# A change to a kernel

A Trainium2 kernel in raw Bass. Each change is traced through the code before it is run; then its result is given, and at the end why.

## The inputs

From the reference program:

~~~python
D_MODEL = 1024
BATCH = 1
SEQ = 256
DEPTH = 1
DEC_BATCH = 8
DEC_SEQ = 4
PAST_LEN = 1024
PAGE_SIZE = 128
M_HEADS = 4
M_DH = D_MODEL // 8
M_WIDTH = M_HEADS * M_DH
M_CHUNK = 64
A_HEADS = 8
A_KV = 2
A_HPG = A_HEADS // A_KV
A_DH = 64
A_WIDTH = A_HEADS * A_DH
CMP_STRIDE = 16
CMP_LEN = 2 * CMP_STRIDE
SEL_LEN = 64
N_SEL = 16
WINDOW = 512
Q_BLOCK = 128
SEL_Q_BLOCK = 64
ROPE_THETA = 500000.0
ROT_DIM = A_DH // 4
ATT_SCALE = A_DH ** -0.5
N_EXPERTS = 32
TOP_K = 4
D_EXPERT = D_MODEL
SWIGLU_LIMIT = 7.0
SWIGLU_ALPHA = 1.702
MOE_BLOCK = 128
EPS = 1e-6
IN_SIZES = (M_WIDTH, M_WIDTH, M_WIDTH, M_WIDTH, M_HEADS, M_HEADS, A_WIDTH, 6 * A_KV * A_DH, 3 * A_HEADS, D_MODEL, D_MODEL)
N_IN = 4 * M_WIDTH + 2 * M_HEADS + A_WIDTH + 6 * A_KV * A_DH + 3 * A_HEADS + 2 * D_MODEL
F_GATE_OFF = 4 * M_WIDTH + M_HEADS
kernel_name = 'hybrid_mlstm_nsa_moe_adaln_step'
~~~

The reference program's inputs, by name, type and shape:

~~~text
x_prompt: float32 [1, 256, 1024]
x_sample: float32 [8, 4, 1024]
cache_nsa_kv: float32 [1, 80, 128, 4, 2, 64]
state_win_kv: float32 [1, 8, 512, 2, 2, 64]
state_mlstm_C: float32 [1, 8, 4, 128, 128]
state_mlstm_n: float32 [1, 8, 4, 128]
state_mlstm_m: float32 [1, 8, 4]
page_table: int32 [8, 8]
c_prompt: float32 [1, 1024]
c_sample: float32 [8, 1024]
w_ada: float32 [1, 1024, 6144]
b_ada: float32 [1, 6144]
g_mix: float32 [1, 1024]
g_ffn: float32 [1, 1024]
w_in: float32 [1, 1024, 5408]
b_in: float32 [1, 5408]
q_norm_g: float32 [1, 64]
k_norm_g: float32 [1, 3, 64]
cmp_pe_k: float32 [1, 32, 64]
cmp_pe_v: float32 [1, 32, 64]
cmp_w_k: float32 [1, 32, 64, 64]
cmp_w_v: float32 [1, 32, 64, 64]
w_up_m: float32 [1, 512, 1024]
w_up_a: float32 [1, 512, 1024]
w_out: float32 [1, 1024, 1024]
w_router: float32 [1, 1024, 32]
b_router: float32 [1, 32]
w_gu: float32 [1, 32, 1024, 2048]
b_gu: float32 [1, 32, 2048]
w_dn: float32 [1, 32, 1024, 1024]
b_dn: float32 [1, 32, 1024]
~~~

## The kernel

This version passes the check below. Parts that the changes do not touch are left out, as marked.

~~~python
import numpy as np
import concourse.bass as bass
from concourse import mybir
from contextlib import ExitStack
F32 = mybir.dt.float32
BF16 = mybir.dt.bfloat16
I32 = mybir.dt.int32
U32 = mybir.dt.uint32
ALU = mybir.AluOpType
ACT = mybir.ActivationFunctionType
AX = mybir.AxisListType
P = 128
D = 1024
SEQ = 256
DB, DT = 8, 4
NTOK = SEQ + DB * DT
TILES = [(0, 128), (128, 128), (256, 32)]
# ... lines 18 to 25 left out
NEXP, TOPK = 32, 4
CAP = 64
OVER = (NTOK * TOPK + NEXP * (CAP - 1)) // CAP - NEXP
# ... lines 29 to 40 left out
def constants():
# ... lines 42 to 52 left out
    ang[:NTOK] = pos[:, None] * inv[None, :]
# ... lines 54 to 76 left out
    combo, j, tt = i // 32, (i % 32) // DT, i % DT
# ... lines 78 to 96 left out
    t["slot"] = np.tile(np.concatenate([np.arange(1, CAP + 1)] * 2), (P, 1))
# ... lines 98 to 110 left out
        self.eng, self.own, self.sem, self.count = eng, own, sem, {}
# ... lines 112 to 116 left out
def program(nc, a, outs):
# ... lines 118 to 122 left out
    with ctx:
# ... lines 124 to 126 left out
        def sem(name):
            if name not in names:
                names[name] = ctx.enter_context(nc.semaphore(name))
            return names[name]
        mod_dram = nc.dram_tensor("mod_rows", [1 + DB * DT, 6 * D], F32).ap()
# ... lines 132 to 157 left out
        hT = take(8, NTOK)
        qT = take(HPG, NTOK)
        qrT = take(HPG, NTOK)
        kselT = take(NTOK)
        kwinT = take(NTOK)
        oT = take(4, NTOK)
        hmT = take(MH, NTOK)
# ... lines 165 to 168 left out
        mq = take(8, NTOK)
# ... lines 170 to 192 left out
        def barrier(eng, who):
            n = barriers[who] = barriers.get(who, 0) + 1
            eng.drain().then_inc(sem("stage_left"), 1)
            eng.wait_ge(sem("stage_left"), 5 * n)
# ... lines 197 to 207 left out
        def chunk_of(tag):
            kind, n = tag[0:2]
            if kind == "ada":
                rows = slice(tag[2] * 512, tag[2] * 512 + 512)
# ... lines 212 to 222 left out
        chunk_at = {c[0]: n for n, c in enumerate(chunks)}
# ... lines 224 to 240 left out
        gi, gf, gb, ga_, gM, gnd, gml = (take(NTOK) for _ in range(7))
        gtmp = take(NTOK)
# ... lines 243 to 245 left out
        moT = take(MH, NTOK)
# ... lines 247 to 303 left out
        gffn = arena[:, mq.offset + 4 * NTOK:mq.offset + 4 * NTOK + D]
        at[0] = ARENA - 16 * NTOK
        gT = take(16, NTOK)
        mod = arena[:, gT.offset:gT.offset + 4 * D]
        KEPT = ARENA - 16 * NTOK - 348
# ... lines 309 to 315 left out
        assert at[0] <= ARENA - 16 * NTOK, at[0]
# ... lines 317 to 363 left out
        def bc(v, n):
            return v.partition_broadcast(n)
# ... lines 366 to 369 left out
        small = [(rows85[0:8, :], cols_of(0, 8)), (rows85[8:12, :], cols_of(1536, 4)),
# ... lines 371 to 376 left out
                 (gffn[0:9, :], bc(A["g_ffn"][0], 9)),
                 (mod[0:9, :], bc(A["b_ada"][0][2 * D:], 9))]
        row_bias = [(rowbias[:, 0:512], bc(b_in[1024:1536], P)), (rowbias[:, 512:ZN], bc(b_in[2048:3360], P))]
        further = [(C[:, NEAR:], A["tables"][:, NEAR:])]
        for kind, name in enumerate(("cmp_w_k", "cmp_w_v")):
# ... lines 382 to 391 left out
        merged = gT[:, 0:8, :]
        at[0] = BASE
        squares = take(D)
        h2 = take(3, D)
        scale2 = take(2, D)
        shift2 = take(2, D)
# ... lines 398 to 403 stand in the diff
        at[0] = w2.offset
        gate1 = take(2, D)
        assert at[0] <= BASE
        at[0] = 5 * WORDS
        bparts = take(3, D, dt=BF16)
        assert at[0] <= oT.offset
        mixed = arena[:, 38400 - 512:38400]
        assert h2T.offset + 8 * NTOK <= 38400 - 512
# ... lines 412 to 437 left out
        at[0] = gT.offset + 8 * NTOK
# ... lines 439 to 447 left out
        xT = take(8, CAP)
        gbuf = take(512)
        sgb = take(512)
        ub = take(512)
        assert at[0] <= h2.offset, at[0]
        at[0] = after_small
        actT = take(4, 2 * CAP)
        yb = take(512)
        oh = take(3, CAP)
        goh = take(3, 2 * CAP)
        GT = take(NTOK)
        bsel_gu = take(CAP, dt=BF16)
        bsel_dn = take(CAP, dt=BF16)
        ohb = take(3, CAP, dt=BF16)
# ... lines 462 to 464 left out
        assert at[0] <= gT.offset + 8 * NTOK
# ... lines 466 to 469 left out
        rests = [squares, arena[:, gbuf.offset:gbuf.offset + D], x[:, 2, :]]
        sample_mid = ub.bitcast(BF16)
        cb = arena[:, scale2.offset:scale2.offset + D].rearrange("p (a b) -> p a b", a=2)
        fin = arena[:, scale2.offset:scale2.offset + 3 * D].rearrange("p (a b) -> p a b", a=3)
        ROUNDS_OVER = -(-NTOK // CAP) - 1
        def ebank(k):
            return (bank_v + bank_s)[k]
        block = ctx.enter_context(nc.Block())
        def pe_late(pe, mm, tr, col_chunk, used):
            w = weights(pe, ("up_a", 0))
            for m in range(8):
                b = fill(pe, "v", ("up_a", m))
                for t in range(4):
                    last = mm(b[:, 0:NTOK], w[:, t, m * P:(m + 1) * P], oT[:, t, :], t == 0, t == 3)
# ... lines 484 to 498 left out
            def turn_rows(k, half):
# ... lines 500 to 503 left out
                for j in range(4):
                    last = tr(b[:, j * n:(j + 1) * n], h2[0:n, i, (4 * half + j) * P:(4 * half + j + 1) * P])
# ... lines 506 to 547 left out
            def beside(bank, half):
                return ebank(bank)[half * CAP:(half + 1) * CAP, :]
            def first_gather():
                pe.wait_ge(sem("spread_ready"), 1)
                for i, (o, n) in enumerate(TILES):
# ... lines 553 to 555 left out
            def gather(count):
                pe.wait_ge(sem("spread_ready"), count)
                pe.wait_ge(sem("parts_ready"), 3)
                for i, parts in enumerate((first_parts, second_parts)):
# ... lines 560 to 565 left out
            def turn(bank, rows, per):
                for j in range(4):
                    c = j // per * per * P + j % per
                    last = tr(ebank(bank)[:, j * P:(j + 1) * P], rows[:, c:c + (P - 1) * per + 1:per])
                return last
            def combine(bank, i):
                o, n = TILES[i]
                if i == 2:
                    for p0, half, c0 in SAMPLE_QUARTERS:
                        hp = slice(half * CAP, (half + 1) * CAP)
                        last = mm(ebank(bank)[p0:p0 + 32, 0:256], GT[hp, o:o + n], yb[hp, c0:c0 + 256], True, True)
                    return last
                for half in range(2):
                    hp = slice(half * CAP, (half + 1) * CAP)
                    last = mm(ebank(bank + half)[0:n, :], GT[hp, o:o + n], yb[hp, :], True, True)
                return last
            def pe_block(e):
# ... lines 583 to 600 left out
                pe.wait_ge(sem("y_drained"), e + 1)
# ... lines 602 to 605 left out
                pe.wait_ge(sem("spread_turned"), e + 1)
                pe.wait_ge(sem("sum_drained"), 3 * e + 1)
                pe.sem_inc(sem("sum_seen"), 1)
                combine(2, 2).then_inc(sem("sum_filled"), 1)
                pe.wait_ge(sem("act_ready"), e + 1)
                turn(6, ub, 4).then_inc(sem("act_turning"), 1)
                pe.wait_ge(sem("rows_copied"), e + 2)
# ... lines 613 to 618 stand in the diff
                        for half in range(2):
                            last = mm(beside(4, half), actT[:, j, c * CAP:(c + 1) * CAP], w[:, j, half * 512:half * 512 + 512],
                                      False, c == 1 and j == 3)
                        if c == 0 and j % 2:
                            i = j // 2
# ... lines 624 to 633 stand in the diff
            for i, (o, n) in enumerate(TILES):
                last = mm(b[:, 0:NEXP], K("ones", n), picked[0:n, i, :], i == 0, i == 2)
# ... lines 636 to 645 stand in the diff
                between(done)
                turn(r, 1)
                between(done)
                compress(r, 0)
                compress(r, 1)
                norm(r)
# ... lines 652 to 671 left out
                    between(r)
                    between(r)
        def blocks(eng, body, first=0):
            with eng.Fori(first, NEXP) as e:
                body(e)
            n = eng.value_load(over_n[0:1, 0:1], min_val=0, max_val=OVER)
# ... lines 678 to 683 stand in the diff
                v(ve.memset(t_.rearrange("p a b -> p (a b)"), 0.0))
            for m in range(8):
                b = got(("up_a", m))
                tt(gT[:, 8 + m, :], b[:, 0:NTOK], gT[:, 8 + m, :], mul, VD)
                tt(merged[:, m, :], gT[:, m, :], gT[:, 8 + m, :], add, "merged_ready")
            def bias_part(k):
# ... lines 690 to 695 left out
            def residual(i, half):
                o, n = TILES[i]
                hs = slice(half * 512, half * 512 + 512)
                b = got(("mix", half, i))
                if i < 2:
                    tt(mixed[0:n, :], b[0:n, :], gate1[0:n, 0, hs], mul, VD)
# ... lines 702 to 705 left out
                tt(x[0:n, i, hs], x[0:n, i, hs], mixed[0:n, :], add, "x_mixed")
                tt(h2[0:n, i, hs], x[0:n, i, hs], scale2[0:n, i // 2, hs], mul)
            def rows2(k):
# ... lines 709 to 712 left out
                for half in range(2):
                    hs = slice(half * 512, (half + 1) * 512)
                    stt(h2[0:n, i, hs], h2[0:n, i, hs], ss2[0:n, i:i + 1], shift2[0:n, i // 2, hs], mul, add, "h2_rows")
# ... lines 716 to 743 left out
            for p0, half, c0 in SAMPLE_QUARTERS:
                copy(xq[p0:p0 + 32, :], x[0:32, 2, half * 512 + c0:half * 512 + c0 + 256])
            for t_ in (yb, GT, ohx):
# ... lines 747 to 758 left out
            for i, (o, n) in enumerate(TILES):
                ts(ss2[0:n, i:i + 1], m8[0:n, i, 0:1], -1.0, mul, name="top_negated")
            placed(2)
            def spread_rows(dst, e):
                return ve.tensor_tensor(dst, K("slot", P, 0, CAP).unsqueeze(1).to_broadcast([P, 3, CAP]),
                                        slot_of_tok[:, :, bass.ds(e, 1)].to_broadcast([P, 3, CAP]), ALU.is_equal)
            def gated_rows(e):
                for i in range(3):
                    last = ve.scalar_tensor_tensor(out=goh[:, i, :], in0=K("slot"), scalar=slot_of_tok[:, i, bass.ds(e, 1)],
                                                   in1=gate_of_tok[:, i, bass.ds(e, 1)].to_broadcast([P, 2 * CAP]),
# ... lines 769 to 775 left out
            for name in ("gu_drained", "y_drained", "sum_drained"):
                ve.nop().then_inc(sem(name), 1)
            def select(dst, e):
                return ve.tensor_scalar(dst[0:96, :], ohx[0:96, bass.ds(e, 1)].to_broadcast([96, CAP]), 1.0, None, mul)
# ... lines 780 to 783 left out
            for i, (o, n) in enumerate(TILES):
                tt(EL[0:n, i, :], EL[0:n, i, :], picked[0:n, i, :], mul)
            red(ssa[:, 0:3], EL, add)
            for i, (o, n) in enumerate(TILES):
                recip(ssa[0:n, i:i + 1], ssa[0:n, i:i + 1])
                ts(G0[0:n, i, :], EL[0:n, i, :], ssa[0:n, i:i + 1], mul)
            v(gated_rows(0), "gated_ready")
            o3 = lambda t_: t_.rearrange("p (b e) -> p b e", b=OVER)
            full = [P, OVER, NEXP]
            def over_blocks():
                ts(ov, cnt, float(CAP), ALU.is_gt)
                for j in range(2, ROUNDS_OVER + 1):
                    ts(ovs, cnt, float(CAP * j), ALU.is_gt)
# ... lines 797 to 805 left out
            def over_experts():
# ... lines 807 to 813 left out
                ts(rnd64, rnd64, float(CAP), mul, float(CAP), add)
# ... lines 815 to 821 left out
            for i, (o, n) in enumerate(TILES):
# ... lines 823 to 825 left out
            for i, (o, n) in enumerate(TILES):
# ... lines 827 to 832 left out
            def ve_block(e):
                ve.wait_ge(sem("gate_filled"), e + 1)
                ve.tensor_scalar(gbuf, ebank(0)[:, :], 7.0, None, mn).then_inc(sem("g_ready"), 1)
# ... lines 836 to 839 left out
                ve.tensor_scalar(ub, ebank(1)[:, :], 7.0, -7.0, mn, mx).then_inc(sem("gu_drained"), 1)
                ve.wait_ge(sem("gu_product"), e + 1)
                ve.wait_ge(sem("gu_drained"), e + 2)
                ve.scalar_tensor_tensor(out=ub, in0=ub, scalar=1.0, in1=sgb, op0=add, op1=mul).then_inc(sem("act_ready"), 1)
# ... lines 844 to 846 left out
                for k, i in enumerate(ORDER):
                    o, n = TILES[i]
                    ve.wait_ge(sem("sum_filled"), 3 * e + k + 1)
                    if i == 2:
                        ve.tensor_tensor(cb[:, 0, 0:256], ebank(2)[:, 0:256], gate2q, mul).then_inc(sem("sum_drained"), 1)
                        ve.wait_ge(sem("sum_drained"), 3 * e + k + 2)
                        ve.tensor_tensor(xq, xq, cb[:, 0, 0:256], add).then_inc(sem("sum_added"), 1)
                        ve.wait_ge(sem("sum_added"), 3 * e + k + 1)
                        continue
                    for half in range(2):
                        ins = ve.tensor_tensor(cb[0:n, half, :], ebank(2 + half)[0:n, :], gate2[0:n, i // 2, half * 512:half * 512 + 512], mul)
                    ins.then_inc(sem("sum_drained"), 1)
                    ve.wait_ge(sem("sum_drained"), 3 * e + k + 2)
                    for half in range(2):
                        hs = slice(half * 512, half * 512 + 512)
                        ins = ve.tensor_tensor(x[0:n, i, hs], x[0:n, i, hs], cb[0:n, half, :], add)
                    ins.then_inc(sem("sum_added"), 1)
                    ve.wait_ge(sem("sum_added"), 3 * e + k + 1)
                ve.wait_ge(sem("dn_filled"), 2 * e + 1)
# ... lines 866 to 872 stand in the diff
            over_experts()
# ... lines 874 to 890 stand in the diff
            def rms2(k):
                i = ORDER[k]
                n = TILES[i][1]
                if k < 2:
                    se.wait_ge(sem("x_mixed"), k + 3)
                    act(squares[0:n, :], x[0:n, i, :], ACT.Square, accum_out=ss2[0:n, i:i + 1])
                    act(ss2[0:n, i:i + 1], ss2[0:n, i:i + 1], ACT.Sqrt, "rms", bias=K("eps", n), scale=1.0 / D)
                    return
                se.wait_ge(sem("x_mixed"), 2 * k + 1)
                act(squares[0:n, 0:512], x[0:n, i, 0:512], ACT.Square, accum_out=ssa[0:n, 3:4])
                act(ssa[0:n, 3:4], ssa[0:n, 3:4], ACT.Identity, bias=K("eps", n), scale=1.0 / D)
                se.wait_ge(sem("x_mixed"), 2 * k + 2)
                act(squares[0:n, 512:], x[0:n, i, 512:], ACT.Square, accum_out=ss2[0:n, i:i + 1])
                act(ss2[0:n, i:i + 1], ss2[0:n, i:i + 1], ACT.Sqrt, "rms", bias=ssa[0:n, 3:4], scale=1.0 / D)
            def rows2_turned(k):
                i = ORDER[k]
                o, n = TILES[i]
                for half in range(2):
                    b = got(("h2T", i, half))
                    act(h2T[:, 4 * half:4 * half + 4, o:o + n], b[:, 0:4 * n].rearrange("p (j n) -> p j n", j=4), ACT.Copy, SD)
# ... lines 911 to 916 left out
            se.nop().then_inc(sem("spread_turned"), 1)
            def rows_copy(count):
                se.wait_ge(sem("rows_filled"), count)
                se.activation(xr[:, :], ebank(5)[:, :], ACT.Copy).then_inc(sem("rows_copied"), 1)
            def rows_turned(count):
                se.wait_ge(sem("rows_turning"), count)
                se.activation(xT.rearrange("p (h j) s -> p j h s", h=2), ebank(7).rearrange("p (j h s) -> p j h s", j=4, h=2),
                              ACT.Copy).then_inc(sem("rows_turned"), 1)
            rows_copy(1)
            rows_turned(1)
            for i, (o, n) in enumerate(TILES):
# ... lines 928 to 930 left out
            for i, (o, n) in enumerate(TILES):
                hi = (first_parts[:, 0, :], second_parts[:, 0, :], sample_parts)[i]
                act(hi[0:n, :], h2[0:n, i, :], ACT.Copy, "high_parts")
            for i, (o, n) in enumerate(TILES):
                se.wait_ge(sem("rest_ready"), i + 1)
                if i == 2:
                    act(sample_mid[0:n, :], rests[i][0:n, :], ACT.Copy)
                mid = (first_parts[:, 1, :], second_parts[:, 1, :], sample_parts[32:64, :])[i]
                act(mid, rests[i][0:n, :], ACT.Copy, "middle_parts")
            def se_block(e):
                se.wait_ge(sem("g_ready"), e + 1)
                se.activation(sgb, gbuf, ACT.Sigmoid, scale=1.702).then_inc(sem("sigmoid_ready"), 1)
                rows_copy(e + 2)
# ... lines 944 to 955 stand in the diff
                dma(dst[0:DB * DT, 1, :], mod_dram[1:1 + DB * DT, part * D:(part + 1) * D], name)
                dma(dst[:, 0, :], bc(mod_dram[0, part * D:(part + 1) * D], P), name)
            mod_rows(gate1, 2, "gate1_rows")
            for i, (o, n) in enumerate(TILES):
                src = A["x_prompt"][0][o:o + n] if i < 2 else A["x_sample"].rearrange("b t d -> (b t) d")
                dma(x[0:n, i, :], src, "x_again")
            dma(brow[0:32, :], A["b_gu"][0][:, 0:D], "bias_loaded")
            dma(brow[32:64, :], A["b_gu"][0][:, D:2 * D], "bias_loaded")
            dma(brow[64:96, :], A["b_dn"][0], "bias_loaded")
            mod_rows(scale2, 4, "scale2_rows")
            mod_rows(shift2, 3, "scale2_rows")
            dma(wr, A["w_router"][0].rearrange("(t p) e -> p t e", p=P), "router_loaded")
            dma(brt, bc(A["b_router"][0], P), "router_loaded")
            pool.wait_ge(sem("bias_parts"), 1)
            for k in range(3):
                for j in range(3):
# ... lines 972 to 985 stand in the diff
            def load_chunk(k, e):
                if k < 4:
                    src = wg[bass.ds(e, 1), k * 256:(k + 1) * 256, :]
                else:
                    src = wd[bass.ds(e, 1), (k - 4) * 512:(k - 3) * 512, :]
                sp.dma_start(eslots[k], src.rearrange("o (p t) n -> p (o t n)", p=P)).then_inc(sem(f"expert_weights_{k}"), 16)
# ... lines 992 to 1003 left out
            def reload(e1, expert):
                for k in range(6):
                    if k < 4:
                        sp.wait_ge(sem("gu_filled"), 4 * e1 - 3 + k)
                    else:
                        sp.wait_ge(sem("dn_filled"), 2 * e1 + (k - 5))
                    load_chunk(k, expert)
            with sp.Fori(1, NEXP) as e:
                reload(e, e)
            sp.wait_ge(sem("over_known"), 1)
            n = sp.value_load(over_n[0:1, 0:1], min_val=0, max_val=OVER)
            with sp.If(n > 0):
# ... lines 1016 to 1031 stand in the diff
            sp.wait_ge(sem("output_stored"), 16 * 8)
            barrier(sp, "sp")
        @block.tensor
        def _(pe):
            def mm(out, l, r, first, last):
                return pe.matmul(out, l, r, start=first, stop=last)
            def tr(out, in_):
                n = in_.shape[0]
                return pe.transpose(out, in_, ident[0:n, 0:n])
# ... lines 1041 to 1045 left out
            for t in range(8):
                last = tr(b[:, t * 9:t * 9 + 9], crow[0:9, t * P:(t + 1) * P])
            filled("v", last)
            for i, (o, n) in enumerate(TILES):
                pe.wait_ge(sem("x_normed"), i + 1)
                for half in range(2):
                    b = fill(pe, "s", ("hT", i, half))
                    for j in range(4):
                        last = tr(b[:, j * n:(j + 1) * n], x[0:n, i, (4 * half + j) * P:(4 * half + j + 1) * P])
# ... lines 1055 to 1071 left out
            def ada_turn(part):
                after(pe, "v", ("ada", part))
                b = fill(pe, "v", ("adaT", part))
                for a_ in range(2):
                    last = tr(b[:, a_ * P:(a_ + 1) * P], quarters_of[:, part, a_ * P:(a_ + 1) * P])
# ... lines 1077 to 1081 left out
            filled("s", tr(b[:, 0:85], rows85[0:85, :]))
# ... lines 1083 to 1089 left out
            def row_chunk(c):
                w_ = ROW_CHUNKS[c][1]
                w = weights(pe, ("row", c))
                for i, (o, n) in enumerate(TILES):
                    b = fill(pe, "v", ("row", c, i))
                    for t in range(8):
# ... lines 1096 to 1099 left out
                        else:
                            for j, (c0, cw) in enumerate(quarters(w_)):
# ... lines 1102 to 1104 left out
            def col_group(c, m):
# ... lines 1106 to 1108 left out
                for t in range(8):
                    last = mm(b[:, 0:NTOK], cur["col"][:, t, m * P:(m + 1) * P], hT[:, t, :], t == 0, t == 7)
# ... lines 1111 to 1120 left out
            def turn_tile(i):
                o, n = TILES[i]
                pe.wait_ge(sem("q_rows"), i + 1)
                for name, src in (("q", qn), ("qr", qr)):
                    b = fill(pe, "s", (name, i))
                    for j in range(4):
                        last = tr(b[:, j * n:(j + 1) * n], src[0:n, i % 2, j * P:(j + 1) * P])
# ... lines 1128 to 1130 left out
                tr(b[:, 0:n], kvrows(i, n, 2))
                filled("s", tr(b[:, n:2 * n], kvrows(i, n, 4)))
            def prompt_out(i):
                pe.wait_ge(sem("cmp_probs"), i + 1)
                b = fill(pe, "s", ("pc", i))
                filled("s", tr(b[:, 0:P], sc_c[:, i, :]))
# ... lines 1137 to 1148 left out
            for name, c in (("gi", ZI), ("gf", ZF)):
                b = fill(pe, "v", name)
                for i, (o, n) in enumerate(TILES):
                    last = tr(b[0:4, o:o + n], ze(i, n, c, 4))
# ... lines 1153 to 1162 left out
            for kp in range(4):
                c = (kp % 2) * 512 + (kp // 2) * P
                last = tr(b[:, kp * P:(kp + 1) * P], pair[:, c:c + P])
# ... lines 1166 to 1178 left out
            filled("v", tr(b[:, 0:P], vc_heads.rearrange("p h n -> p (h n)")))
# ... lines 1180 to 1182 left out
            for i in range(2):
                for g in range(2):
                    b = fill(pe, "v", ("cs", i, g))
                    gp = slice(g * DH, (g + 1) * DH)
# ... lines 1187 to 1198 left out
            filled("v", tr(b[:, 0:32], n0r[0:32, :]))
# ... lines 1200 to 1202 left out
            for i, (o, n) in enumerate(TILES):
                tr(b[0:n, i * 4:i * 4 + 4], ga_[0:4, o:o + n])
                tr(b[0:n, 12 + i * 4:16 + i * 4], gnd[0:4, o:o + n])
            tr(b[0:32, 24:28], gws[0:4, :])
            tr(b[0:32, 28:32], gwi[0:4, :])
            filled("v", tr(b[0:8, 32:36], gwc[0:4, :]))
# ... lines 1209 to 1213 left out
            for h in range(MH):
                q_, k_ = mq[:, h, :], mq[:, 4 + h, :]
                b = fill(pe, "v", ("krow", h))
                for i, (o, n) in enumerate(TILES):
                    last = tr(b[0:n, o:o + P], k_[:, o:o + n])
                filled("v", last)
                b = fill(pe, "v", ("M", h))
                filled("v", mm(b[:, 0:NTOK], K("head_row", 4, h * P, (h + 1) * P), gM[0:4, :], True, True))
# ... lines 1222 to 1227 left out
                for half in range(2):
                    b = fill(pe, "s", ("CT", h, half))
                    for j in range(4):
                        bb = half * 4 + j
                        last = tr(b[:, j * P:(j + 1) * P], C0h[:, h % 2, bb * P:(bb + 1) * P])
# ... lines 1233 to 1237 left out
                v_ = [ze(i, n, ZV + h * MD, MD) for i, (o, n) in enumerate(TILES)]
# ... lines 1239 to 1277 left out
                for i, (o, n) in enumerate(TILES):
                    last = tr(b[:, o:o + n], hrw[0:n, h % 2, o:o + P])
                filled("v", last)
                gate_groups(HEAD_GATES[h][4])
            def scores(u):
# ... lines 1283 to 1286 left out
                gp = slice(g * DH, (g + 1) * DH)
# ... lines 1288 to 1291 left out
            def turned(u):
# ... lines 1293 to 1296 left out
                for m in range(2 * nt):
                    last = tr(b[:, m * P:(m + 1) * P], Su[:, u % 2, m * P:(m + 1) * P])
# ... lines 1299 to 1319 left out
            barrier(pe, "pe")
# ... lines 1321 to 1338 left out
            def keys(r, quads):
                tv = rows_of(r)
                for q4 in quads:
                    b = fill(pe, "s", ("ks", r, q4))
                    for q in range(4):
                        m, par = (4 * q4 + q) // 2, q % 2
                        last = tr(b[:, q * P:(q + 1) * P], tv[m][:, par, 2 * P:3 * P])
# ... lines 1346 to 1352 left out
            def window(r):
                pe.wait_ge(sem(f"win_rows_{r % 2}"), 32 * (r // 2 + 1))
                for q2 in range(2):
                    b = fill(pe, "s", ("kw", r, q2))
                    for q in range(4):
                        last = tr(b[:, q * P:(q + 1) * P], wns[r % 2][:, q2, q, 0:P])
# ... lines 1359 to 1366 left out
            def rows(r):
                pe.wait_ge(sem("vc_shifted"), r + 1)
                b = fill(pe, "v", ("vc_rows", r))
                for b2 in range(2):
                    last = tr(b[0:NC_S, b2 * P:(b2 + 1) * P], vc2[:, b2, 0:NC_S])
                filled("v", last)
            def four(tag, width, lhs, rhs):
                b = fill(pe, "v", tag)
                for c in range(4):
                    b2, g = c // 2, c % 2
                    gp = slice(g * DH, (g + 1) * DH)
# ... lines 1378 to 1380 left out
            def up(r, count):
                if r < 3:
                    return
                for _ in range(count):
# ... lines 1385 to 1388 left out
                    for t in range(4):
                        last = mm(b[:, 0:NTOK], cur["up"][:, t, m * P:(m + 1) * P], hmT[:, t, :], t == 0, t == 3)
# ... lines 1391 to 1401 left out
            def pick(r):
# ... lines 1403 to 1406 left out
                filled("s", tr(b[0:NC_S, 0:P], pnrm[:, 0:NC_S]))
# ... lines 1408 to 1412 left out
            def recent(r):
# ... lines 1414 to 1421 left out
                for t in range(4):
                    last = tr(b[:, t * P:(t + 1) * P], Sw[:, t * P:(t + 1) * P])
                filled("s", last)
                b = fill(pe, "s", ("PTv", r))
                filled("s", tr(b[0:32, 0:P], Sw[:, 512:544]))
# ... lines 1427 to 1438 left out
            def select(r):
                tv = rows_of(r)
                for half in range(2):
                    pe.wait_ge(sem("sel_probs"), 2 * r + half + 1)
                    b = fill(pe, "s", ("PTs", r, half))
                    for t in range(4):
                        last = tr(b[:, t * P:(t + 1) * P], Ss[:, (half * 4 + t) * P:(half * 4 + t + 1) * P])
                    filled("s", last)
                b = fill(pe, "s", ("PTn", r))
                filled("s", tr(b[0:32, 0:P], Ss[:, 1024:1056]))
# ... lines 1449 to 1467 left out
            for r in range(4):
                last = tr(b[0:DH, r * P:(r + 1) * P], orow[:, r, :])
            filled("v", last)
            pe.wait_ge(sem("prompt_out"), 1)
            for i in range(2):
                b = fill(pe, "s", ("oT", i))
                for t in range(4):
                    last = tr(b[:, t * P:(t + 1) * P], ob[:, i, t * P:(t + 1) * P])
                filled("s", last)
            barrier(pe, "pe")
            pe_late(pe, mm, tr, col_chunk, used)
        def store_state(eng, dma, h):
            eng.wait_ge(sem("new_state"), h + 1)
            dma(C_prompt[0][0, h], Cpr[:, h % 2, :], f"state_stored_{h % 2}")
            dma(C_sample[0][:, h].rearrange("b v k -> v b k"), C0h[:, h % 2, :].rearrange("p (b k) -> p b k", b=DB), f"state_stored_{h % 2}")
        @block.vector
        def _(ve):
# ... lines 1485 to 1487 left out
            def tt(out, p, q, op, name=None):
                v(ve.tensor_tensor(out, p, q, op), name)
# ... lines 1490 to 1513 left out
            for i, (o, n) in enumerate(TILES):
# ... lines 1515 to 1517 left out
            def ada_part(part):
                b = got(("ada", part))
                for j in range(4):
                    cs = slice((part - 2) * D + j * 256, (part - 2) * D + (j + 1) * 256)
                    tt(mod[0:9, cs], b[32 * j:32 * j + 9, 0:256], mod[0:9, cs], add, VD if j == 3 else None)
            def row_chunk(c):
                _, w_, zc = ROW_CHUNKS[c]
                for i, (o, n) in enumerate(TILES):
# ... lines 1526 to 1530 left out
                    for j, (c0, cw) in enumerate(parts):
# ... lines 1532 to 1549 left out
            for half in range(2):
                hs = slice(4 * half, 4 * half + 4)
                for t in (4 * half, 4 * half + 2):
                    ts(hT[:, t, 0:SEQ], hT[:, t, 0:SEQ], smod[:, 0, t, 0:1], mul, smod[:, 1, t, 0:1], add)
                hs_ = hT[:, hs, SEQ:NTOK].rearrange("p t (b d) -> p t b d", d=DT)
                tt(hs_, hs_, smod[:, 0, hs, 1:9].unsqueeze(3).to_broadcast([P, 4, DB, DT]), mul)
                tt(hs_, hs_, smod[:, 1, hs, 1:9].unsqueeze(3).to_broadcast([P, 4, DB, DT]), add, "h_even")
# ... lines 1557 to 1621 left out
            copy(gi[0:4, :], b[0:4, 0:NTOK], VD)
            b = got("gf")
            copy(gf[0:4, :], b[0:4, 0:NTOK], VD)
# ... lines 1625 to 1709 left out
            for i, (o, n) in enumerate(TILES):
# ... lines 1711 to 1717 left out
            for h in range(MH):
# ... lines 1719 to 1731 left out
                for i, (nc_, dc, n) in enumerate(((0, 128, P), (129, 257, P), (258, 386, 32))):
# ... lines 1733 to 1748 left out
                hs = hrw[0:32, hb, 256:384]
                stt(hs, b[0:32, 0:128], wiT[0:32, h:h + 1], hs, mul, add, VD)
# ... lines 1751 to 1755 left out
                ts(hs, hs, d_, mul)
# ... lines 1757 to 1780 left out
                tt(hmT[:, h, :], b[:, 0:NTOK], moT[:, h, :], mul, VD)
            def masked(u):
                br, i, g, jp = UNITS[u]
                nk, ub = (i + 1) * P, u % 2
                b = got(("sc", u))
                m0 = CC["causal"][1] - nk
                s3 = Su[:, ub, 0:2 * nk].rearrange("p (h n) -> p h n", h=2)
# ... lines 1788 to 1810 left out
            barrier(ve, "ve")
# ... lines 1812 to 1824 left out
            def compress(r, kind):
# ... lines 1826 to 1833 left out
                for g in range(2):
                    gb_ = slice(g * P, (g + 1) * P)
# ... lines 1836 to 1879 left out
            def spans(r):
# ... lines 1881 to 1889 left out
                for half in range(2):
                    for m in range(2):
                        cs = slice(m * 256, (m + 1) * 256)
# ... lines 1893 to 1896 left out
            def up(r, count):
                if r == 3:
                    for _ in range(count):
                        m = next(up_steps)
                        b = got(("up_m", m))
                        tt(gT[:, m, :], b[:, 0:NTOK], gT[:, m, :], mul, VD)
# ... lines 1903 to 1930 left out
            barrier(ve, "ve")
            ve_late(ve, v, got, copy, tt, ts, stt, red, recip)
        @block.scalar
        def _(se):
            s = Steps(se, "scalar_step", sem)
            def act(out, in_, f, name=None, **kw):
                s(se.activation(out, in_, f, **kw), name)
# ... lines 1938 to 1943 left out
            for i, (o, n) in enumerate(TILES):
                act(sqs[0:n, :], x[0:n, i, :], ACT.Square, accum_out=ssum[0:n, i:i + 1])
                act(ssum[0:n, i:i + 1], ssum[0:n, i:i + 1], ACT.Sqrt, "rms", bias=K("eps", n), scale=1.0 / D)
            for i, (o, n) in enumerate(TILES):
                for half in range(2):
                    b = got(("hT", i, half))
                    act(hT[:, 4 * half:4 * half + 4, o:o + n], b[:, 0:4 * n].rearrange("p (j n) -> p j n", j=4), ACT.Copy, SD)
            b = got("cols")
            act(mix_cols.rearrange("p a b -> p (a b)"), b[:, 61:85], ACT.Copy, "cols_ready")
            act(colT[:, 0:61], b[:, 0:61], ACT.Copy, SD)
            act(colT[:, 4:8], colT[:, 4:8], ACT.Copy, scale=MD ** -0.5)
            se.wait_ge(sem("prompt_cleared"), 1)
            act(cTp[:, :, 2, 0:16], colT[:, 29:61].rearrange("p (k l) -> p k l", k=2), ACT.Copy)
# ... lines 1957 to 1960 left out
            def col_group(c, m):
                b = got(("col", c, m))
                k = c * 4 + m
                act(mq[:, k, :], b[:, 0:NTOK], ACT.Identity, SD, bias=colT[:, k:k + 1], scale=MD ** -0.5 if c else 1.0)
            groups = iter(GATE_GROUPS)
            def gate_groups(count):
                for _ in range(count):
# ... lines 1968 to 1971 left out
                    act(dst, b[:, 0:NTOK], ACT.Sigmoid, SD, bias=colT[:, k:k + 1])
# ... lines 1973 to 1975 left out
            def turned_tile(i):
                o, n = TILES[i]
                for name, dst in (("q", qT), ("qr", qrT)):
                    b = got((name, i))
                    act(dst[:, :, o:o + n], b[:, 0:4 * n].rearrange("p (j n) -> p j n", j=4), ACT.Copy, SD)
                b = got(("k", i))
                act(kselT[:, o:o + n], b[:, 0:n], ACT.Copy)
                act(kwinT[:, o:o + n], b[:, n:2 * n], ACT.Copy, SD)
            def prompt_probs(i):
                b = got(("pc", i))
                act(ptc[:, i, :], b[:, 0:P], ACT.Copy, SD)
# ... lines 1987 to 2000 left out
            for i, (o, n) in enumerate(TILES):
# ... lines 2002 to 2004 left out
            for kind in range(2):
                for g in range(2):
                    for par in range(2):
                        c = (2 * kind + par) * P
                        act(cTp[par * DH:(par + 1) * DH, kind, g, :], b[g * DH:(g + 1) * DH, c:c + P], ACT.Copy,
# ... lines 2010 to 2029 left out
            for h in range(MH):
# ... lines 2031 to 2036 left out
                for half in range(2):
                    b = got(("CT", h, half))
                    act(CTh[:, hb, half * 512:(half + 1) * 512], b[:, :], ACT.Copy, SD)
                gate_groups(sum(HEAD_GATES[h][1:]))
            assert next(groups, None) is None
            def exps(u):
                br, i, g, jp = UNITS[u]
                nk, ub, us = (i + 1) * P, u % 2, u % 4
                se.wait_ge(sem("score_max"), u + 1)
                for hh in range(2):
                    act(Su[:, ub, hh * nk:(hh + 1) * nk], Su[:, ub, hh * nk:(hh + 1) * nk], ACT.Exp, "probs",
                        bias=stat[:, us, 8 + hh:9 + hh], scale=SCALE, accum_out=stat[:, us, 12 + hh:13 + hh])
            turned_steps, exp_steps = iter(range(len(UNITS) + 2)), iter(range(len(UNITS) + 2))
            def unit_turned():
                u = next(turned_steps, len(UNITS) + 2) - 1
                if 0 <= u < len(UNITS):
                    w = 2 * (UNITS[u][1] + 1) * P
                    b = got(("pt", u))
                    act(PTu[:, u % 2, 0:w], b[:, 0:w], ACT.Copy, SD)
# ... lines 2056 to 2059 left out
            barrier(se, "se")
            def turn(r, part):
                for m2 in (2 * part, 2 * part + 1):
                    b = got(("cT", r, 1, m2))
                    for g in range(2):
                        act(cTs[1][:, g, :, m2 * 32:(m2 + 1) * 32], b[:, g * 256:(g + 1) * 256].rearrange("p (s u) -> p u s", u=8),
                            ACT.Copy, SD if g else None)
# ... lines 2067 to 2072 left out
            def keys(r, quads):
                for q4 in quads:
                    b = got(("ks", r, q4))
                    act(ksT[:, q4 // 2, (q4 % 2) * 512:(q4 % 2) * 512 + 512], b[:, :], ACT.Copy, SD)
# ... lines 2077 to 2079 left out
            def window(r):
                for q2 in range(2):
                    b = got(("kw", r, q2))
                    act(kwT[:, q2, :], b[:, :], ACT.Copy, SD)
# ... lines 2084 to 2096 left out
            def pick(r):
                b = got(("PTc", r))
                act(PTc[0:NC_S, :], b[0:NC_S, 0:P], ACT.Copy, SD)
            def recent(r):
                b = got(("PTw", r))
                act(PTw[:, 0:4, :], b[:, :].rearrange("p (t n) -> p t n", t=4), ACT.Copy, SD)
                b = got(("PTv", r))
                act(PTw[0:32, 4, :], b[0:32, 0:P], ACT.Copy, SD)
                for half, hi in ((0, 512), (1, 1056)):
                    cs = slice(512 * half, hi)
                    after(se, "v", ("sc_s", r, half))
                    act(Ss[:, cs], Ss[:, cs], ACT.Exp, "sel_probs", bias=st4[:, 1:2], scale=SCALE, accum_out=st4[:, 5 + 2 * half:6 + 2 * half])
            def select(r):
                for half in range(2):
                    b = got(("PTs", r, half))
                    act(PTs[:, 4 * half:4 * half + 4, :], b[:, :].rearrange("p (t n) -> p t n", t=4), ACT.Copy, SD)
                b = got(("PTn", r))
                act(PTs[0:32, 8, :], b[0:32, 0:P], ACT.Copy, SD)
# ... lines 2115 to 2118 left out
            for i in range(2):
                b = got(("oT", i))
                act(oT[:, :, i * P:(i + 1) * P], b[:, :].rearrange("p (t n) -> p t n", t=4), ACT.Copy, SD)
            barrier(se, "se")
            se_late(se, act, got)
        @block.gpsimd
        def _(pool):
            def dma(out, in_, name, tiny=False):
                pool.dma_start(out, in_, allow_slow_non_contiguous=tiny).then_inc(sem(name), 16)
# ... lines 2128 to 2133 left out
            def window_rows(r):
                for b2 in range(2):
                    dma(wns[r % 2][:, b2, :, :], A["state_win_kv"][0][2 * r + b2].rearrange("(c p) a g d -> p c (a g d)", p=P),
# ... lines 2137 to 2191 left out
            barrier(pool, "pool")
            pool_late(pool, dma)
        @block.sync
        def _(sp):
# ... lines 2196 to 2240 left out
            barrier(sp, "sp")
# ... lines 2242 to 2248 left out
            barrier(sp, "sp")
# ... lines 2250 to 2270 left out
~~~

## The check

Each version is built for the chip and then run in the instruction-level simulator with its race detector on. The run must end, and the outputs must be finite and agree with the reference within bounds. A version can fail by a data race, a semaphore race, a deadlock, NaN or inf, wrong values, a read of memory that it has not written, or a refusal by the build. The simulator fills memory that was never written with NaN and refuses most reads of bytes that still belong to an earlier tile.

## Change 1, to the kernel above

~~~diff
--- before.py
+++ after.py
@@ -398,6 +398,7 @@
         h2T = take(8, NTOK)
         assert at[0] <= 38400
         gate2 = arena[:, h2T.offset:h2T.offset + 2 * D].rearrange("p (a b) -> p a b", a=2)
+        gate2y = gate2[:, 1, 0:512]
         gate2q, xq = (arena[:, shift2.offset + D + n * 256:shift2.offset + D + (n + 1) * 256] for n in range(2))
         SAMPLE_QUARTERS = [(32 * c, c // 2, (c % 2) * 256) for c in range(4)]
         brow = arena[:, h2T.offset:h2T.offset + D]
@@ -613,6 +614,11 @@
                 turn(7, xr, 2).then_inc(sem("rows_turning"), 1)
                 pe.wait_ge(sem("act_turned"), e + 1)
                 for c in range(2):
+                    if c == 1:
+                        pe.wait_ge(sem("gated_ready"), e + 1)
+                        for i, (o, n) in enumerate(TILES):
+                            last = tr(ebank(6)[:, o:o + n], goh[0:n, i, :])
+                        last.then_inc(sem("spread_turning"), 1)
                     pe.wait_ge(sem(f"expert_weights_{4 + c}"), 16 * e + 16)
                     w = W[4 + c].rearrange("p (t n) -> p t n", t=4)
                     for j in range(4):
@@ -624,10 +630,6 @@
                             pe.wait_ge(sem("sum_drained"), 3 * e + i + 2)
                             combine(2, i).then_inc(sem("sum_filled"), 1)
                     last.then_inc(sem("dn_filled"), 1)
-                pe.wait_ge(sem("gated_ready"), e + 1)
-                for i, (o, n) in enumerate(TILES):
-                    last = tr(ebank(6)[:, o:o + n], goh[0:n, i, :])
-                last.then_inc(sem("spread_turning"), 1)
             pe.wait_ge(sem("bias_placed"), 16 * 9)
             first_gather()
             b = fill(pe, "v", "count")
@@ -636,10 +638,19 @@
             filled("v", last)
             pe.wait_ge(sem("rows_copied"), 1)
             turn(7, xr, 2).then_inc(sem("rows_turning"), 1)
-            blocks(pe, pe_block)
-            barrier(pe, "pe")
-            for i in range(3):
-                combine(2 * i, i).then_inc(sem("tail_filled"), 1)
+            done = blocks(pe, pe_block)
+            pe.wait_ge(sem("spread_turned"), done + 1)
+            pe.wait_ge(sem("sum_drained"), 3 * done + 1)
+            pe.sem_inc(sem("sum_seen"), 1)
+            pe.wait_ge(sem("y_gated"), 1)
+            for i in range(2):
+                o, n = TILES[i]
+                for half in range(2):
+                    hp = slice(half * CAP, (half + 1) * CAP)
+                    mm(ebank(2 * i + half)[0:n, :], GT[hp, o:o + n], ub[hp, :], True, True).then_inc(sem("tail_filled"), 1)
+            pe.wait_ge(sem("y_drained"), done + 1)
+            pe.sem_inc(sem("sum_seen"), 1)
+            combine(5, 2).then_inc(sem("tail_filled"), 1)
             barrier(pe, "pe")
         def rounds(turn, near, compress, norm, rows, score, pick, spans, recent, recent_out, select, between):
             def front(r, done):
@@ -678,6 +689,7 @@
             with eng.If(n > 0):
                 with eng.Fori(NEXP, NEXP + n) as e:
                     body(e)
+            return NEXP + n
         def ve_late(ve, v, got, copy, tt, ts, stt, red, recip):
             VD, add, mul, sub, mx, mn = "v_drained", ALU.add, ALU.mult, ALU.subtract, ALU.max, ALU.min
             for t_ in (EL, slot_of_tok, gate_of_tok):
@@ -866,7 +878,7 @@
                 select(bsel_dn, e + 1).then_inc(sem("dn_bias_ready"), 1)
                 ve.wait_ge(sem("spread_turning"), e + 1)
                 gated_rows(e + 1).then_inc(sem("gated_ready"), 1)
-            ve.wait_ge(sem("gate2_rows"), 16 * 5)
+            ve.wait_ge(sem("gate2_rows"), 16 * 7)
             ve_block(0)
             over_blocks()
             ve_block(1)
@@ -874,17 +886,16 @@
             for i in range(3):
                 ve_block(2 + i)
                 over_rows(i)
-            blocks(ve, ve_block, 5)
-            barrier(ve, "ve")
-            for i, (o, n) in enumerate(TILES[0:2]):
-                ve.wait_ge(sem("tail_filled"), i + 1)
-                for half in range(2):
-                    hs = slice(half * 512, half * 512 + 512)
-                    tt(fin[0:n, i, hs], ebank(2 * i + half)[0:n, :], gate2[0:n, 0, hs], mul, "y_gated")
-            tt(fin[:, 1, 512:], fin[:, 1, 512:], x[:, 1, 512:], add, "y_rows_late")
-            ve.wait_ge(sem("tail_filled"), 3)
-            tt(fin[:, 2, 0:256], ebank(4)[:, 0:256], gate2q, mul)
-            tt(fin[:, 2, 0:256], fin[:, 2, 0:256], xq, add, "y_rows_late")
+            done = blocks(ve, ve_block, 5)
+            ve.wait_ge(sem("y_drained"), done + 1)
+            ve.tensor_tensor(ub, yb[:, :], gate2y, mul).then_inc(sem("y_gated"), 1)
+            for i, half in ((0, 1), (1, 0), (1, 1)):
+                hs = slice(half * 512, half * 512 + 512)
+                ve.wait_ge(sem("tail_filled"), 2 * i + half + 1)
+                tt(fin[:, i, hs], ebank(2 * i + half)[:, :], x[:, i, hs], add, "y_rows")
+            ve.wait_ge(sem("tail_filled"), 5)
+            tt(fin[:, 2, 0:256], ebank(5)[:, 0:256], gate2q, mul)
+            tt(fin[:, 2, 0:256], fin[:, 2, 0:256], xq, add, "y_rows")
             barrier(ve, "ve")
         def se_late(se, act, got):
             SD = "s_drained"
@@ -944,12 +955,13 @@
                 se.wait_ge(sem("act_turning"), e + 1)
                 se.activation(actT.rearrange("p j s -> p (j s)"), ebank(6)[:, :], ACT.Copy).then_inc(sem("act_turned"), 1)
                 rows_turned(e + 2)
+                se.wait_ge(sem("spread_turning"), e + 1)
+                se.activation(GT[:, :], ebank(6)[:, 0:NTOK], ACT.Copy).then_inc(sem("spread_turned"), 1)
                 se.wait_ge(sem("dn_filled"), 2 * e + 2)
                 se.activation(yb[:, :], ebank(4)[:, :], ACT.Copy).then_inc(sem("y_drained"), 1)
-                se.wait_ge(sem("spread_turning"), e + 1)
-                se.activation(GT[:, :], ebank(6)[:, 0:NTOK], ACT.Copy).then_inc(sem("spread_turned"), 1)
             blocks(se, se_block)
-            barrier(se, "se")
+            se.wait_ge(sem("tail_filled"), 1)
+            act(squares[:, 0:512], ebank(0)[:, :], ACT.Copy, "first_rows")
             barrier(se, "se")
         def pool_late(pool, dma):
             def mod_rows(dst, part, name):
@@ -972,14 +984,14 @@
                     dma(bias3[32 * k:32 * k + 32, j * D:(j + 1) * D], bparts[32 * j:32 * j + 32, k, :], "bias_placed")
             pool.wait_ge(sem("v_filled"), tags["v"].index(("router", 1)) + 1)
             dma(gate2[:, 0, :], bc(mod_dram[0, 5 * D:6 * D], P), "gate2_rows")
+            for half in range(2):
+                c = 5 * D + half * 512
+                dma(gate2y[half * CAP:(half + 1) * CAP, :], bc(mod_dram[0, c:c + 512], CAP), "gate2_rows")
             for p0, half, c0 in SAMPLE_QUARTERS:
                 c = 5 * D + half * 512 + c0
                 dma(gate2q[p0:p0 + 32, :], mod_dram[1:1 + DB * DT, c:c + 256], "gate2_rows")
-            barrier(pool, "pool")
-            for i, half in ((0, 0), (0, 1), (1, 0)):
-                hs = slice(half * 512, half * 512 + 512)
-                pool.wait_ge(sem("y_gated"), 2 * i + half + 1)
-                pool.tensor_tensor(fin[:, i, hs], fin[:, i, hs], x[:, i, hs], ALU.add).then_inc(sem("y_rows"), 1)
+            pool.wait_ge(sem("first_rows"), 1)
+            pool.tensor_tensor(fin[:, 0, 0:512], squares[:, 0:512], x[:, 0, 0:512], ALU.add).then_inc(sem("y_rows_first"), 1)
             barrier(pool, "pool")
         def sp_late(sp):
             wg, wd = A["w_gu"][0], A["w_dn"][0]
@@ -1016,16 +1028,15 @@
                 with sp.Fori(0, n) as b:
                     expert = sp.value_load(over_e[0:1, bass.ds(b, 1)], min_val=0, max_val=NEXP - 1)
                     reload(NEXP + b, expert)
-            barrier(sp, "sp")
-            for i, half in ((0, 0), (0, 1), (1, 0), (1, 1)):
+            for k, (i, half) in enumerate(((0, 1), (0, 0), (1, 0), (1, 1))):
                 o, n = TILES[i]
                 hs = slice(half * 512, half * 512 + 512)
-                if (i, half) == (1, 1):
-                    sp.wait_ge(sem("y_rows_late"), 1)
+                if (i, half) == (0, 0):
+                    sp.wait_ge(sem("y_rows_first"), 1)
                 else:
-                    sp.wait_ge(sem("y_rows"), 2 * i + half + 1)
+                    sp.wait_ge(sem("y_rows"), 2 * i + half)
                 sp.dma_start(y_prompt[0][o:o + n, hs], fin[0:n, i, hs]).then_inc(sem("output_stored"), 16)
-            sp.wait_ge(sem("y_rows_late"), 2)
+            sp.wait_ge(sem("y_rows"), 4)
             for p0, half, c0 in SAMPLE_QUARTERS:
                 c = half * 512 + c0
                 sp.dma_start(y_sample.rearrange("b t d -> (b t) d")[:, c:c + 256], fin[p0:p0 + 32, 2, 0:256]).then_inc(sem("output_stored"), 16)
~~~

### Trace

1. Hunks in order.
 - New view `gate2y = gate2[:, 1, 0:512]`, in h2T's words.
 - `pe_block`: the `goh` transposes into bank 6 move from the block's end to the start of c == 1.
 - PE tail: a barrier goes; there are four matmuls from `GT` and `ub` into banks 0 to 3 and `combine(5, 2)` into bank 5. `tail_filled` reaches 5, with two more `sum_seen`.
 - `blocks` returns `NEXP + n`.
 - VE: `gate2_rows` is awaited at 112. The tail writes `ub` (`y_gated`) and `fin` (`y_rows`).
 - ACT: the `GT` copy precedes the `yb` copy; the tail copies bank 0 to `squares` (`first_rows`).
 - Pool: two more gate DMAs and one add (`y_rows_first`).
 - SP: new store order and waits.

2. Could the moved transposes overwrite bank 6 while ACT reads it? `turn(6, ub, 4)` is read by ACT, which raises `act_turned`; PE waits `act_turned` at e + 1 before the c loop. In the next block, `turn(6, ...)` comes after `spread_turned >= e + 1`. For e = 0 the ACT nop gives 1; for e = 1 the value 2 comes from block 0's GT copy. Bank 6 therefore alternates under waits.

3. Is `GT` overwritten before the older block's combines have read it? In block e they are `combine(2, 2)`, then tiles 0 and 1 at c == 0, j = 1 and 3. All are issued before the c == 1 transposes, whose last one increments `spread_turning`. The Trainium skill's TensorE page says matmuls start and complete in program order, so the ACT copy after `spread_turning >= e + 1` follows every read.

4. The bank 4 accumulation is interrupted by transposes. They target bank 6, and the skill's PSUM page confines the clearing of bits to the bank written, so bank 4's partial sums stand. `last` is reassigned by the following `mm` before `dn_filled`. The reused `i` is not read at c == 1.

5. Does the earlier `gated_ready` wait make a cycle? Block e needs `gated_ready >= e + 1`. VE gives 1 before its blocks, and block e - 1 gives e + 1 after `spread_turning >= e`. For e = 0 the wait is met at once; for e = 10, VE's block 9 needs `spread_turning` 10, raised in PE's block 9. VE's block e needs `sum_filled` 3e + 3 and `dn_filled` 2e + 1, both raised without the c == 1 part. ACT needs `spread_turning`, raised before c == 1's matmuls. There is no cycle.

6. ACT's swap means `spread_turned` no longer implies that `yb` is drained. PE's `pe.wait_ge(sem("y_drained"), e + 1)` stands earlier in the block than `combine(2, 2)`, so both inputs are covered. `yb` is rewritten only after `dn_filled >= 2e + 2`, which follows the combines.

7. Tail counts, with done = NEXP + n. `spread_turned` is 1 + done. `sum_drained` is 1 + 3·done, exactly the wait. `y_drained` is 1 + done, counting VE's nop. With n = 0 these are 33, 97 and 33. PE alone raises `tail_filled`: 1 to 4 per matmul, then 5. VE waits 2, 3, 4, 5; ACT waits 1. All match. No wait on `sum_seen` is printed; the extra increments come from PE, in order.

8. Is `ub` free when VE overwrites it? Its last reader is PE's `turn(6, ub, 4)`. VE waits `y_drained` at done + 1, raised by ACT after `dn_filled`, which PE raises after that turn. VE's own last `ub` write lies behind `act_ready`, which PE awaited. Closed by the `y_drained` wait.

9. Arithmetic: `yb` holds half 0 on partitions 0–63 and half 1 on 64–127. `gate2y` receives columns 5D to 5D + 511 on the first 64 and the next 512 on the rest. Scaling before `GT` gives the same product, because prompt tokens share one gate row. Samples use unscaled `yb` with `gate2q`, as before.

10. Who writes `gate2y` first? Two pool DMAs, each counted 16: 1 + 2 + 4 = 7 gives 112, awaited by VE before block 0. The bytes are h2T words 1024 to 1535 of 2304. The router wait in front of them also guards `gate2[:, 0, :]`, words 0 to 1023. Word 1024 falls in t = 3, which both ranges touch, and each router tile reads all t. Printed gate reads use `i // 2` = 0, so slot 1 has no other printed user. Lines that might place more there are left out.

11. Banks in the tail. VE's reads of banks 0 and 1 precede `act_ready`, and later `y_gated`; banks 2 and 3 are freed by `sum_drained`. Bank 5 was copied to `xr`, and the last block waits `rows_copied >= e + 2`. ACT reads bank 0 while VE reads 1, 2, 3: different banks, so no collision. `combine(5, 2)` puts the two row tiles in different quadrants, the form used by `combine(2, 2)`.

12. Does `fin` collide with `cb`? `fin[:, 0, :]` is exactly `cb`, 1024 words. VE waits the last `sum_added` before `y_gated`, and pool's write follows `first_rows`, `tail_filled` and `y_gated`. The same chain covers pool's read of `x`. `fin` ends at `shift2.offset + D`, below `gate2q` and `xq`.

13. Operands: VE adds one PSUM bank and SBUF `x`; pool adds two SBUF tensors; ACT copies PSUM to SBUF. All are allowed.

14. Does `squares[:, 0:512]` overlap something live? It starts at BASE. `xT`, `gbuf`, `sgb` and `ub` end at or below `h2.offset`, which is BASE + 1024, so the printed assert alone would allow `ub` inside `squares`; then ACT's copy would clash with PE reading `ub`. `rests` uses `squares` and `gbuf`'s 1024 words side by side, which points to separation for those two, but `ub`'s base is left out. This remains open rather than a finding.

15. SP: (0,1) waits `y_rows` 1, (0,0) waits `y_rows_first`, (1,0) waits 2, (1,1) waits 3; VE produces in that order, and the sample add makes 4. Eight stores make 128, as awaited. Each engine loses exactly one barrier, so 5·n stays consistent; the dependences it carried are replaced by the chains in steps 7, 8, 11 and 12.

16. No printed line gives a fault. The riskiest new access is the reuse of `ub` as the gated operand, closed by VE's `y_drained >= done + 1` and PE's `y_gated` waits. The residual doubt is a race through the unseen placement of `squares` or `gate2y`. The forecast is that the version will pass.

Verdict before the run: it passes the check (chance of passing: 77 in 100).

### Result

The version passed the check. It also gave the right result on a Trainium2 chip.

## Why change 1 passed

A near version failed with a data race:

~~~text
PsumBankConflict: PSUM bank conflict (core 0): DVE READ(bank_s0) and the earlier Activation READ(bank_s0) both use PSUM bank 4, partitions 0-31, and nothing orders them: the earlier instruction is Activation instruction #485 and engine DVE is only synchronized with Activation instructions through #482.
Prior Instruction I-6535 : ACT Activation wait:S[dn_filled]>=R[Activation_tmp_6532] out=[dt.float32@arena_set+45692:[[47396, 128], [1, 512]]] in=[dt.float32@bank_s0_set:[[512, 128], [1, 512]], 0, 1, 0] func=ActivationFunctionType.Copy  update:S[y_drained]++1
[cut]
~~~

From that version to this one:

~~~diff
--- before.py
+++ after.py
@@ -888,6 +888,6 @@
                 over_rows(i)
             done = blocks(ve, ve_block, 5)
-            ve.wait_ge(sem("dn_filled"), 2 * done)
-            ve.tensor_tensor(ub, ebank(4)[:, :], gate2y, mul).then_inc(sem("y_gated"), 1)
+            ve.wait_ge(sem("y_drained"), done + 1)
+            ve.tensor_tensor(ub, yb[:, :], gate2y, mul).then_inc(sem("y_gated"), 1)
             for i, half in ((0, 1), (1, 0), (1, 1)):
                 hs = slice(half * 512, half * 512 + 512)
~~~

The fragile place is the vector engine's first tail instruction, right after its last block. The near version waited `ve.wait_ge(sem("dn_filled"), 2 * done)` and read `ebank(4)`. In the last block the scalar engine waits for that same semaphore value and then runs `se.activation(yb[:, :], ebank(4)[:, :], ACT.Copy)`. One event released both readers of the bank, and neither waited for the other. The message names this pair: Activation I-6535, which waits on `dn_filled` and increments `y_drained`, and a DVE read of `bank_s0`, with DVE synchronized only through Activation #482.

Here `ve.wait_ge(sem("y_drained"), done + 1)` makes the vector engine wait for that copy. The semaphore starts at 1 from a vector nop and gains one per block, so the value needs the last copy; with `n = 0` it is 33. The operand is now `yb` in SBUF. The wait therefore orders the read after the write of `yb`, and the vector engine no longer reads bank 4 in the tail.

The deciding rule is the Trainium skill's PSUM page: two engines on one bank and quadrant collide, reads against reads included. The message agrees. A version with only one of the two edits is not run.

The trace in hindsight. The forecast was right. Steps 7 and 8 decided it: `y_drained` reaches 1 + done, and that wait follows the last drain. The trace applied the wait to the reuse of `ub`. It did not say that the same wait orders the vector read of `yb` after the scalar copy, nor consider a direct read of bank 4.

Step 14 rested on left-out lines for the base of `ub`; the pass settles in the simulator that the `squares` copy does not race with it. Step 7 left any waits on `sum_seen` open, and step 10 left open other users of its words; the run met no fault from either.

To carry over. When a tail is taken out from behind a barrier, check whether its first PSUM read waits on the same fill semaphore as another engine's drain of that bank; if so, wait for the drain's own increment and read the drained copy.
